# A change to a kernel

A Trainium2 kernel in raw Bass. Each change is traced through the code before it is run; then its result is given, and at the end why.

## The inputs

From the reference program:

~~~python
D_MODEL = 1024
BATCH = 1
SEQ = 512
DEPTH = 2
CHUNK = 64
N_EVEN = (DEPTH + 1) // 2
N_ODD = DEPTH // 2
D_MIX = D_MODEL
D_A = D_MIX // 2
A_HEADS = 8
A_HEAD_DIM = D_A // A_HEADS
A_CONV = 4
LRU_C = 8.0
D_B = D_MIX // 2
B_GROUPS = 8
B_GROUP_DIM = D_B // B_GROUPS
SGU_BLOCK = 128
N_HEADS = 16
HEAD_DIM = D_MODEL // N_HEADS
N_PREV_CHUNKS = 8
BAND = (N_PREV_CHUNKS + 1) * CHUNK
MAX_REL = 256
N_REL = 2 * MAX_REL + 1
D_FF = 2752
FFN_CONV = 3
EPS = 1e-6
NEG_INF = -1e30
kernel_name = "hybrid_rglru_sgu_bandattn_convffn"
~~~

The reference program's inputs, by name, type and shape:

~~~text
x: float32 [1, 512, 1024]
norm_ab: float32 [1, 1024]
w_in_ab: float32 [1, 1024, 2048]
lru_conv_w: float32 [1, 4, 512]
lru_conv_b: float32 [1, 512]
lru_gate_r_w: float32 [1, 8, 64, 64]
lru_gate_r_b: float32 [1, 512]
lru_gate_i_w: float32 [1, 8, 64, 64]
lru_gate_i_b: float32 [1, 512]
lru_lambda: float32 [1, 512]
sgu_ln_g: float32 [1, 512]
sgu_ln_b: float32 [1, 512]
sgu_w: float32 [1, 8, 128, 128]
sgu_b: float32 [1, 8, 128]
w_out_ab: float32 [1, 1024, 1024]
norm_attn: float32 [1, 1024]
w_qkv: float32 [1, 1024, 3072]
rel_bias: float32 [1, 16, 513]
w_o: float32 [1, 1024, 1024]
norm_ffn: float32 [2, 1024]
ffn_w_up: float32 [2, 1024, 5504]
ffn_conv_w: float32 [2, 3, 5504]
ffn_conv_b: float32 [2, 5504]
ffn_w_down: float32 [2, 2752, 1024]
norm_final: float32 [1024]
~~~

## The kernel

This version passes the check below. Parts that the changes do not touch are left out, as marked.

~~~python
from contextlib import ExitStack
import numpy as np
import concourse.bass as bass
from concourse import mybir
F32 = mybir.dt.float32
F32R = mybir.dt.float32r
ACT = mybir.ActivationFunctionType
ALU = mybir.AluOpType
P = 128
D = 1024
T = 512
KT = D // P
# ... lines 13 to 22 left out
FF_TAIL = D_FF - FF_PAIRS * P
FF_KT = FF_PAIRS + 1
EPS = 1e-6
MASKED = 1e30
RAW = 6
RING = 3
UNIT = KT * P
FIRST = UNIT // 2
WARM_UP = 11
ROW = 2048
FIRST_LOADS = "w0 x0 w1 x1 x2 w2 x3 x4 w3 x5 x6 w4 x7 w5 w6 w7".split()
FIRST_SPLITS = "w0 x0 w1 x1 x2 w2 s0 x3 s1 x4 w3 s2 x5 s3 x6 w4 s4 x7 s5 w5 s6 s7 w6 w7".split()
FIRST_LOWS = "x0 x1 x2 x3 s1 x4 s2 x5 s3 x6 s4 x7 s5 s6 s7".split()
STAT_AT = KT - 3
U_AX, U_BU = 0, 9
U_BV, U_GATES = [4, 5, 7, 8], 6
U_AG, U_SGU = [13, 14, 16, 17], 15
U_OUT = 18
U_UP = [U_OUT + KT, 0]
U_DOWN = [U_UP[0] + 2 * FF_PAIRS + 1, 0]
U_QKV = U_DOWN[0] + 3 * KT
U_V = U_QKV
U_QK0 = U_V + 4
U_PAIR = U_QK0 + 2
U_LATE = U_PAIR + 3 * PAIRS - 3
U_WO = U_QKV + 3 * PAIRS
U_UP[1] = U_WO + KT
U_DOWN[1] = U_UP[1] + 2 * FF_PAIRS + 1
MT_ROW = KT // 2
U_ROWS = U_DOWN[1] + 3 * MT_ROW
UNITS = U_ROWS + FF_KT // 2
TURNS = UNITS // RAW - 3
DOWN_KT = [8, 8, FF_KT - 16]
N_NORMS = 5
C_GAIN = 0
C_FFN = C_GAIN + N_NORMS * KT
FFN_COLS = FF_KT * 8
C_LRU = C_FFN + 2 * FFN_COLS
N_PARAMS = C_LRU + MT_A * 8
EXT = T + P
EXT_CLIP = T - MAX_REL - 1
STAT_BANK = 7
MIX_BANKS = [0, 1, 2, 5]
BV_BANKS = [3, 4, 6, 7]
SQUARE_BANKS = [3, 4, 6]
ROOT_BANK, NEWTON_BANK = 3, 4
LAM_BANK = 6
WIDE_BANK = 3
DECAY_BANKS = [0, 2, 1, 5]
ROOT_BANKS = [2, 5]
AG_BANKS = [3, 5, 0, 1]
SGU_BANKS = [4, 6, 7]
OUT_AHEAD = 2
WO_AHEAD = 5
LATE_READY = PAIRS // 2 - 1
LATE_ORDER = [2, 3, 0, 1, 4, 5]
LATE_STEPS = [(m, k) for m in LATE_ORDER for k in range(PAIRS // 2 - 1)] + [(m, PAIRS // 2 - 1) for m in range(6)]
LATE_STEPS += [(m, k) for m in range(6, 8) for k in range(PAIRS // 2)]
LATE_ENDS = {LATE_STEPS[n][0]: n // KT + 1 for n in range(KT - 1, 4 * KT, KT) if LATE_STEPS[n][1] == PAIRS // 2 - 1}
UP_BANKS = [0, 1, 2, 5, 6, 7]
CONV_BANKS = [3, 4]
ATT_PROJ_BANKS = [0, 1]
SCORE_BANKS = [[2, 3], [4, 5], [6, 7]]
Q_AHEAD = 5
AV_AFTER_K = (4, 5)
EARLY = PAIRS // 2
V_BANKS = [0, 2, 5, 6]
LATE_AV_BANKS = [6, 3]
LATE_SQUARE_BANK = 6
LATE_SPLITS = {1: 2, 4: 3}
LATE_SCORE_BANKS = [[2, 0], [4, 5], [6, 7]]
LATE_TR_BANKS = [2, 0, 4, 3, 6]
FIRST_QK_BANKS = [1, 3]
SPARE_BANKS = [6, 3, 7]
ROW_BANKS = [0, 1, 2, 5]
PART_BANK = 6
SCALE_BANK = 3
TURN_BANK = 4
TT = T // P
ROW_SPLIT = 16
AV_BANKS = [2, 4]
EARLY_AV_BANKS = [6, 5]
LAST_AV_BANKS = [7, 5]
EARLY_BANKS = [2, 4]
LAST_EARLY_BANKS = [1, 3, 1, 7]
RES_BANKS = [[6, 2] + [3, 4] * 3, [3, 4] * 4, [1, 7, 2, 0, 4, 5, 3, 7], [3, 4] * 4]
Y_ORDER = [0, 1, 4, 5, 6, 7, 2, 3]
SGU_FILL = [range(0, 3), range(3, 6), range(6, KT)]
SCORE_GROUPS = [[(3, 0)], [(2, 0), (0, 384)], [(1, 0)]]
SCORE_STEPS = [(hh, i) for hh in range(2) for group in SCORE_GROUPS for i, _ in group]
P_OFF = [0, 128, 384, 768]
P_COLS = 1280
TR_GROUPS = [[(hh, i, j) for i, j in blocks] for hh in range(2)
             for blocks in ([(0, 0), (1, 0), (2, 0), (3, 0)], [(1, 1), (2, 1), (3, 1), (3, 3)])]
TR_GROUPS.append([(hh, i, 2) for hh in range(2) for i in (2, 3)])
TR_BANKS = [2, 4, 3, 5, 6]
TR_EACH = len(TR_GROUPS)
KEY_OFF = [0, 512, 1024, 896]
TURNED_AT = [0, 4, 7, 9]
QUARTER = P_COLS // 4
FIRST_UNROLLED, LAST_UNROLLED = 15 * RAW, 22 * RAW
class Steps:
    def __init__(self, sem):
        self.sem, self.n, self.turn, self.per = sem, 0, None, 0
    def enter(self, turn, per):
        self.turn, self.per, self.at = turn, per, self.n
    def leave(self, turns):
        assert self.n - self.at == self.per, (self.n - self.at, self.per)
        self.n, self.turn = self.at + turns * self.per, None
    def value(self):
        return self.n if self.turn is None else self.turn * self.per + self.n
def trunk(nc, x_in, weights, params, rel_rev, ln_g, ln_b, sgu_b, gain_row, out):
    ctx = ExitStack()
    with ctx:
        def persistent(name, shape, dt):
            return ctx.enter_context(nc.sbuf_tensor(name, shape, dt))
        def sem(name):
            return ctx.enter_context(nc.semaphore(name))
        par = persistent("par", [P, N_PARAMS], F32)
        persistent("pad", [P, -(-nc.sbuf_base // ROW) * ROW // 4 - nc.sbuf_base // 4], F32)
        x = persistent("x", [P, KT, T], F32)
        xh_at = nc.sbuf_base
        xh = persistent("xh", [P, KT, T], F32R)
        blocks = nc.alloc_sbuf_tensor_at("blocks", [P, MT_ROW, (TT - 1) * P], F32, offset=xh_at)
        x_rows = nc.alloc_sbuf_tensor_at("x_rows", [P, MT_ROW, (TT - 1) * P], F32, offset=xh_at + MT_ROW * (TT - 1) * P * 4)
        xl_at = nc.sbuf_base
        xl = persistent("xl", [P, KT, T], F32R)
        rows_out = nc.alloc_sbuf_tensor_at("rows_out", [P, TT + 2, T], F32, offset=xl_at)
        gain_rows = rows_out[:, TT + 1]
# ... lines 152 to 214 left out
        with ExitStack() as phase:
# ... lines 216 to 223 left out
            pth = att_mem("pth", [P, 2, P_COLS], F32R)
            ptl_at = nc.sbuf_base
            ptl = att_mem("ptl", [P, 2, P_COLS], F32R)
            pt = nc.alloc_sbuf_tensor_at("pt", [P, 2, P_COLS], F32, offset=ptl_at)
            p_sb_at = nc.sbuf_base
            p_sb = att_mem("p_sb", [P, 2, P_COLS], F32)
# ... lines 230 to 234 left out
            p_blocks = [att_mem("p_blocks0", [P, 4, QUARTER], F32),
                        nc.alloc_sbuf_tensor_at("p_blocks1", [P, 4, QUARTER], F32, offset=p_sb_at)]
# ... lines 237 to 239 left out
        p_d = nc.dram_tensor("p_scratch", (2, P, P_COLS), F32).ap()
# ... lines 241 to 271 left out
        qkv_out, qk_hi, qk_lo, score_mm, score_out, exp_done, p_norm = (
            sem(n) for n in ("qkv_out", "qk_hi", "qk_lo", "score_mm", "score_out", "exp_done", "p_norm"))
        ptr_mm, ptr_hi, ptr_lo, av_mm, o_half, o_sum, o_hi, o_lo, rsum_inv = (
            sem(n) for n in ("ptr_mm", "ptr_hi", "ptr_lo", "av_mm", "o_half", "o_sum", "o_hi", "o_lo", "rsum_inv"))
        p_turned, p_hi, p_lo, ql_pool = (sem(n) for n in ("p_turned", "p_hi", "p_lo", "ql_pool"))
        p_stored, p_in = ([sem(f"{n}{hh}") for hh in range(2)] for n in ("p_stored", "p_in"))
# ... lines 278 to 280 left out
        def gain(norm, m):
            return par[:, bass.ds(m + (C_GAIN + norm * KT), 1)] if not isinstance(m, int) \
# ... lines 283 to 285 left out
        def tile_of(buf, m):
            return buf[:, m] if isinstance(m, int) else buf[:, bass.ds(m, 1), :]
# ... lines 288 to 314 left out
        def vw_count(c, n):
            return 4 * c + [0, 2, 1, 3][n] + 1 if c < EARLY else 4 * EARLY + 2 * (c - EARLY) + n + 1
        def v_part(group, n, part):
            heads = vo[:, EARLY * group:EARLY * group + EARLY].rearrange("p c a t -> p (c a) t")
            return heads[:, :, HD * (2 * n + part):HD * (2 * n + part) + HD]
        def by_head(v):
            return v.rearrange("p (h d) -> p h d", d=HD)
        def transposed(buf, t):
            if t == TR_EACH - 1:
                return buf[:, :, 1024:1280]
            return buf[:, t // 2, 512 * (t % 2):512 * (t % 2) + 512]
        def transposed_bank(c, t):
            src = bank[tr_bank(c, t)][:]
            return src.rearrange("p (h n) -> p h n", h=2) if t == TR_EACH - 1 else src
        def out_columns(t):
            return bass.AP(out.tensor, P * t, [[MT_ROW * (T - P), P], [T - P, MT_ROW], [1, P]])
        def out_rows(t):
            return bass.AP(out.tensor, D // 2 * (T - P + P * t), [[T, P], [1, T]])
        def tokens(t):
            return slice(P * t, P * t + P)
        def gelu_of_u(m):
            return {0: axp[:, 0, 0:T], MT_A - 1: gu[:]}.get(m, bank[MIX_BANKS[m]][:])
        block = ctx.enter_context(nc.Block())
        @block.sync
        def _(sp):
            def load_unit(c, turn=0):
                n = c + RAW * turn
                if c >= RAW or not isinstance(turn, int):
                    sp.wait_ge(w_lo, n - (RAW - 1))
                at = weights[n] if isinstance(n, int) else weights[bass.ds(n, 1)].rearrange("u p c -> (u p) c")
                sp.dma_start(raw[:, c % RAW, :], at).then_inc(raw_in[c % RAW], 16)
            sp.dma_start(par[:, 0:C_FFN], params[:, 0:C_FFN]).then_inc(gains_in, 16)
            def load_chunk(k):
                unit, odd = divmod(k, 2)
                part = slice(FIRST * odd, FIRST * odd + FIRST)
                sp.dma_start(raw[:, unit, part], weights[unit, :, part]).then_inc(raw_in[unit] if odd else half_in[unit], 16)
            def load_x(m):
                sp.dma_start(x[:, m], x_in[m]).then_inc(x_in_sem[m], 16)
            for step in FIRST_LOADS:
                (load_x if step[0] == "x" else load_chunk)(int(step[1]))
            sp.dma_start(par[:, C_FFN:C_LRU], params[:, C_FFN:C_LRU]).then_inc(par_in, 16)
            for c in range(U_BV[0], RAW):
                load_unit(c)
            sp.dma_start(relt[:], rel_rev).then_inc(rel_in, 16)
            sp.dma_start(lng[:], bass.AP(ln_g.tensor, 0, [[0, P], [1, D_A]])).then_inc(ln_in, 16)
            sp.dma_start(lnb[:], bass.AP(ln_b.tensor, 0, [[0, P], [1, D_A]])).then_inc(ln_in, 16)
            for half in range(2):
                sp.dma_start(sgb[half * 64:half * 64 + 64],
                             bass.AP(sgu_b.tensor, half * P, [[0, 64], [2 * P, GROUPS // 2], [1, P]])
                             ).then_inc(ln_in, 16)
            for c in range(RAW, 2 * RAW + 3):
                load_unit(c)
            sp.wait_ge(ext_done, 1)
            sp.dma_start(ext_d, ext[:]).then_inc(ext_out, 16)
            load_unit(2 * RAW + 3)
            sp.wait_ge(ext_out, 16)
            sp.dma_start(bias_d, bass.AP(ext_d.tensor, P - 1, [[EXT, HEADS], [-1, P], [1, T]])).then_inc(bias_out, 16)
            for c in range(2 * RAW + 4, 3 * RAW):
                load_unit(c)
            sp.wait_ge(bias_out, 16)
            sp.wait_ge(maskt_done, 1)
            sp.dma_start(bias_d[:, 0:CHUNK, T - CHUNK:T].rearrange("h p c -> p h c"), maskt[:]).then_inc(mask_out, 16)
            def store_blocks(c, hh):
                sp.wait_ge(p_turned, 10 * (2 * c + hh) + 10)
                sp.wait_ge(p_in[hh], 64 * c)
                sp.dma_start(p_d[hh], p_blocks[hh][:].rearrange("p b n -> p (b n)")).then_inc(p_stored[hh], 16)
            def load_turned(c, hh):
                sp.wait_ge(p_stored[hh], 16 * c + 16)
                sp.wait_ge(av_mm, 2 * c)
                for b in range(4):
                    sp.dma_start(pt[32 * b:32 * b + 32, hh].rearrange("p (a n) -> p a n", a=4),
                                 bass.AP(p_d.tensor, hh * P * P_COLS + b * QUARTER,
                                         [[P_COLS, 32], [32 * P_COLS, 4], [1, QUARTER]])).then_inc(p_in[hh], 16)
            with sp.Fori(0, FIRST_UNROLLED // RAW - 3) as turn:
                for c in range(3 * RAW, 4 * RAW):
                    load_unit(c, turn)
            n = FIRST_UNROLLED
            for c in range(PAIRS - 1):
                while n < first_unit(c + 1) + RAW:
                    load_unit(n)
                    n += 1
                store_blocks(c, 0)
                store_blocks(c, 1)
                load_turned(c, 0)
                load_turned(c, 1)
            for c in range(n, LAST_UNROLLED):
                load_unit(c)
            with sp.Fori(LAST_UNROLLED // RAW - 3, TURNS - 1) as turn:
                for c in range(3 * RAW, 4 * RAW):
                    load_unit(c, turn)
            sp.wait_ge(w_used, U_DOWN[1])
            sp.dma_start(gain_rows, bass.AP(gain_row.tensor, D // 2, [[0, P], [1, D // 2]])).then_inc(gain_in, 16)
            sp.wait_ge(blocks_done, MT_ROW)
            for c in range(RAW * (TURNS + 2), UNITS):
                load_unit(c)
                n = c - RAW * (TURNS + 2)
                for i in range(4 if n < 8 and n % 2 == 0 else 0):
                    q = n // 2
                    from_blocks = blocks[32 * i:32 * i + 32].rearrange("p b (t c) -> p (b t) c", c=P)
                    to_rows = x_rows[32 * q:32 * q + 32].rearrange("p b (t c) -> p (b t) c", c=P)
                    sp.dma_start(to_rows[:, :, 32 * i:32 * i + 32], from_blocks[:, :, 32 * q:32 * q + 32]
                                 ).then_inc(x_rows_in, 16)
            for t in range(TT):
                if t == 2:
                    for n in range(2):
                        sp.wait_ge(out_dve, 3 + n)
                        sp.dma_start(out_columns(n), x[:, 0:MT_ROW, tokens(n)]).then_inc(out_done, 16)
                if t == 3:
                    sp.wait_ge(out_dve, 6)
                    sp.dma_start(out_columns(2), x[:, 0:MT_ROW, tokens(2)]).then_inc(out_done, 16)
                sp.wait_ge(out_dve, [1, 2, 5, 7][t])
                sp.dma_start(out_rows(t), rows_out[:, t]).then_inc(out_done, 16)
            sp.wait_ge(out_done, 16 * 8)
        @block.gpsimd
        def _(pool):
            steps = Steps(pool_step)
            def link(ins):
                ins.then_inc(pool_step, 1)
                steps.n += 1
                pool.wait_ge(pool_step, steps.value())
            def split_lo(c, turn=0):
                pool.wait_ge(w_hi, c + 1 + RAW * turn)
                low, high = (w[:, c % RING].rearrange("p k c -> p (k c)") for w in (wl, wh))
                nc.gpsimd.tensor_tensor(low[:, 0:FIRST], raw[:, c % RAW, 0:FIRST], high[:, 0:FIRST], ALU.subtract
                                        ).then_inc(w_half, 1)
                nc.gpsimd.tensor_tensor(low[:, FIRST:], raw[:, c % RAW, FIRST:], high[:, FIRST:],
                                        ALU.subtract).then_inc(w_lo, 1)
            nc.gpsimd.memset(eps, EPS).then_inc(const_done, 1)
            nc.gpsimd.memset(idle, 0.0).then_inc(const_done, 1)
            nc.gpsimd.memset(mean_w, 1.0 / D).then_inc(const_done, 1)
            nc.gpsimd.memset(mean_mat[:].bitcast(F32), 1.0 / D).then_inc(const_done, 1)
            link(nc.gpsimd.memset(ident[:], 0.0))
            nc.gpsimd.affine_select(out=ident[:], in_=ident[:], compare_op=ALU.not_equal, fill=1.0, base=0,
                                    pattern=[[-1, P]], channel_multiplier=1).then_inc(ident_done, 1)
            def chunk_lo(k):
                unit, odd = divmod(k, 2)
                part = slice(FIRST * odd, FIRST * odd + FIRST)
# ... lines 452 to 507 left out
            def p_split_lo(c, hh):
                for n in range(2):
                    pool.wait_ge(p_hi, 4 * c + 2 * hh + n + 1)
                    at = slice(2 * QUARTER * n, 2 * QUARTER * n + 2 * QUARTER)
                    nc.gpsimd.tensor_tensor(ptl[:, hh, at], pt[:, hh, at], pth[:, hh, at], ALU.subtract).then_inc(p_lo, 1)
# ... lines 513 to 536 left out
        def _(act):
# ... lines 538 to 580 left out
            def preload(func, at=None):
                nc.scalar.activation(idle2 if at is None else idle_mix[:, at:at + 1], idle, func)
# ... lines 583 to 755 left out
                def down(mm, turn):
                    for u in range(3):
                        split_hi(base + 3 * mm + u + 3, turn)
                    act.wait_ge(x_ready, stage * KT + mm + 1 + 2 * turn)
                    norm_tile(stage + 1, mm + 2 * turn, mm)
                with act.Fori(0, MT_ROW // 2 if layer else KT // 2) as turn:
                    for mm in range(2):
                        down(mm, turn)
                if layer == 0:
                    wide_statistics(stage + 1, U_V + 3)
                    preload(ACT.Exp)
                    split_hi(U_QK0)
            residual_tiles(U_OUT, 0)
            ffn(0)
            act.wait_ge(mask_out, 16)
            def load_bias(c):
                if c >= 2:
                    act.wait_ge(score_out, 8 * (c - 1))
                act.dma_start(bias[:, c % 2], bias_d[2 * c:2 * c + 2].rearrange("h p t -> p h t")
                              ).then_inc(bias_in[c % 2], 16)
            def split_first_v(n):
                if n == 0:
                    act.wait_ge(col_done, 2)
                if n < 3:
                    act.wait_ge(v_mm, n + 1)
                else:
                    act.wait_ge(w_used, U_V + 4)
                nc.scalar.activation(v_part(0, n, 0), by_head(bank[V_BANKS[n]][:]), ACT.Copy,
                                     scale=rstd_col[:, n:n + 1]).then_inc(v_hi_done, 1)
            def split_second_v(n):
                act.wait_ge(vw_out, vw_count(EARLY - 1, n))
                nc.scalar.activation(v_part(1, n, 0), by_head(v_sum[:, n]), ACT.Copy).then_inc(v_hi_done, 1)
            def split_qk(c, which):
                act.wait_ge(qkv_out, 2 * c + which + 1)
                nc.scalar.activation((kh if which else qh)[:], (k_sb if which else q_sb)[:],
                                     ACT.Copy).then_inc(qk_hi, 1)
            def exponentials(c, hh):
                for n, i in ((n, i) for n, (h, i) in enumerate(SCORE_STEPS) if h == hh):
                    act.wait_ge(score_out, 8 * c + n + 1)
                    blk = p_sb[:, hh, P_OFF[i]:P_OFF[i] + P * (i + 1)]
                    nc.scalar.activation(blk, blk, ACT.Exp, scale=-1.0, bias=neg_min[:, 4 * hh + i:4 * hh + i + 1],
                                         accum_out=psums[:, 4 * hh + i:4 * hh + i + 1]).then_inc(exp_done, 1)
            def split_transposed(c, t):
                if t == 0 and c >= 1:
                    act.wait_ge(av_mm, 2 * c)
                act.wait_ge(ptr_mm, t + 1)
                nc.scalar.activation(transposed(pth, t), transposed_bank(c, t), ACT.Copy).then_inc(ptr_hi, 1)
            def half_o(c, hh):
                act.wait_ge(av_mm, 2 * c + hh + 1)
                half, other = slice(HD * hh, HD * hh + HD), slice(HD * (1 - hh), HD * (1 - hh) + HD)
                if hh == 0 and c >= 1:
                    act.wait_ge(o_lo, c)
                nc.scalar.activation(o_sb[half], bank[av_bank(c, hh)][other, :], ACT.Copy).then_inc(o_half, 1)
            def split_o(c):
                act.wait_ge(o_sum, 2 * c + 2)
                nc.scalar.activation(oh[:, c], o_sb[:], ACT.Copy).then_inc(o_hi, 1)
            def normalise(c, hh):
                act.wait_ge(rsum_inv, 2 * c + hh + 1)
                for h, i in SCORE_STEPS:
                    if h == hh:
                        blk = p_sb[:, hh, P_OFF[i]:P_OFF[i] + P * (i + 1)]
                        nc.scalar.activation(blk, blk, ACT.Copy, scale=psums[:, 4 * hh + i:4 * hh + i + 1]
                                             ).then_inc(p_norm, 1)
            def p_split_hi(c, hh):
                act.wait_ge(p_in[hh], 64 * c + 64)
                if c:
                    act.wait_ge(av_mm, 2 * c)
                for n in range(2):
                    at = slice(2 * QUARTER * n, 2 * QUARTER * n + 2 * QUARTER)
                    nc.scalar.activation(pth[:, hh, at], pt[:, hh, at], ACT.Copy).then_inc(p_hi, 1)
            def attend(c):
                unit = split_unit(c)
                load_bias(c + 1)
                exponentials(c, 0)
                normalise(c, 0)
                exponentials(c, 1)
                normalise(c, 1)
                split_qk(c + 1, 0)
                split_hi(unit)
                if c in AV_AFTER_K:
                    split_hi(unit + 1)
                    split_qk(c + 1, 1)
                    if c == EARLY:
                        for n in range(4):
                            split_second_v(n)
                if c:
                    half_o(c - 1, 0)
                    half_o(c - 1, 1)
                if c not in AV_AFTER_K:
                    split_hi(unit + 1)
                if c:
                    split_o(c - 1)
                if c not in AV_AFTER_K:
                    split_qk(c + 1, 1)
                p_split_hi(c, 0)
                if c != EARLY and c != PAIRS - 2:
                    split_hi(unit + 2)
                p_split_hi(c, 1)
                if c == PAIRS - 2:
                    split_hi(unit + 2)
            def attend_last(c):
                unit = split_unit(c)
                for hh in range(2):
                    exponentials(c, hh)
                    normalise(c, hh)
                half_o(c - 1, 0)
                half_o(c - 1, 1)
                split_transposed(c, 0)
                split_o(c - 1)
                split_hi(unit)
                for t in range(1, TR_EACH):
                    split_transposed(c, t)
                split_hi(unit + 1)
                half_o(c, 0)
                half_o(c, 1)
                split_o(c)
                split_hi(unit + 2)
                split_hi(unit + 3)
            load_bias(0)
            split_hi(U_QK0 + 1)
            for n in range(4):
                split_first_v(n)
            split_hi(U_PAIR)
            split_qk(0, 0)
            split_hi(U_PAIR + 1)
            split_qk(0, 1)
            split_hi(U_PAIR + 2)
            for c in range(PAIRS - 1):
                attend(c)
            attend_last(PAIRS - 1)
            for m in range(KT):
                act.wait_ge(x_ready, 2 * KT + m + 1)
                norm_hi(3, m)
                act.wait_ge(x_acc, 3 * KT + m)
                nc.scalar.activation(bank[LATE_SQUARE_BANK][:], x[:, m], ACT.Square).then_inc(x_sq, 1)
                if m in LATE_SPLITS:
                    split_hi(U_UP[1] - 1 + LATE_SPLITS[m])
            wide_statistics(3, U_UP[1] + 3)
            ffn(1)
            for c in range(U_ROWS + 3, UNITS):
                split_hi(c)
            nc.scalar.activation(idle2, idle, ACT.Abs_reciprocal_sqrt, bias=eps)
            act.wait_ge(part_done, 1)
            for t in range(TT):
                if t < TT - 1:
                    act.wait_ge(row_add, t + 1)
                else:
                    act.wait_ge(row_mm, t + 1)
                nc.scalar.activation(sq[:, 0], bank[ROW_BANKS[t]][:], ACT.Square, accum_out=row_sums[:, t:t + 1]
                                     ).then_inc(row_sq, 1)
                act.wait_ge(row_sq, t + 1)
                nc.scalar.activation(root[:, t:t + 1], row_sums[:, t:t + 1], ACT.Abs_reciprocal_sqrt,
                                     scale=1.0 / D, bias=part_eps[:, t:t + 1]).then_inc(root_done, 1)
            act.wait_ge(turned, 1)
            act.wait_ge(col_done, 2 + TT)
            nc.scalar.activation(rows_out[:, TT], bank[TURN_BANK][:], ACT.Copy, scale=rstd_col[:, TT - 1:TT]
                                 ).then_inc(out_act, 1)
            act.wait_ge(out_act, 1)
            act.dma_start(out_rows(TT), rows_out[:, TT]).then_inc(out_done, 16)
        @block.vector
        def _(dve):
            steps = Steps(dve_step)
            def link(ins):
                ins.then_inc(dve_step, 1)
                steps.n += 1
                dve.wait_ge(dve_step, steps.value())
            stt = nc.vector.scalar_tensor_tensor
            tt = nc.vector.tensor_tensor
            ts = nc.vector.tensor_scalar
# ... lines 925 to 937 left out
            def inverse_root(stat, at, t=None, first=None):
                r, t, start = rstd_col[:, at], newt[:, at] if t is None else t, root[:, at]
# ... lines 940 to 1129 left out
            def ffn(layer):
# ... lines 1131 to 1133 left out
                def conv(t, turn, u, c, at):
# ... lines 1135 to 1137 left out
                    tap = [par[:, bass.ds(at + k, 1)] if not isinstance(at, int) else par[:, at + k:at + k + 1]
# ... lines 1139 to 1143 left out
                with dve.Fori(0, FF_PAIRS // 3) as turn:
                    steps.enter(turn, 12)
                    for j in range(3):
# ... lines 1147 to 1154 left out
                        tt(al[:, bass.ds(pair, 1), :], up[:].rearrange("p (a t) -> p a t", a=1),
                           ah[:, bass.ds(pair, 1), :], ALU.subtract).then_inc(act_lo[layer], 1)
# ... lines 1157 to 1165 left out
                   ALU.subtract).then_inc(act_lo[layer], 1)
                if layer:
                    dve.wait_ge(w_used, U_DOWN[1])
                    for b in range(MT_ROW):
                        nc.vector.transpose(blocks[:, b], x[:, MT_ROW + b, 0:P * (TT - 1)]).then_inc(blocks_done, 1)
                stage = 1 + 2 * layer
                base_d = U_DOWN[layer]
                def down(mm, turn):
                    m = mm + 2 * turn
                    dve.wait_ge(w_used, base_d + 3 * mm + 3 + RAW * turn)
                    xm = tile_of(x, m)
                    ps = bank[RES_BANKS[stage][mm]][:]
                    tt(xm, xm, ps if isinstance(m, int) else ps.rearrange("p (a t) -> p a t", a=1),
                       ALU.add).then_inc(x_ready, 1)
                    norm_tile(stage + 1, m, mm)
                with dve.Fori(0, MT_ROW // 2 if layer else KT // 2) as turn:
                    for mm in range(2):
                        down(mm, turn)
                if layer == 0:
                    wide_statistics(stage + 1)
            residual_tiles(U_OUT, 0)
            ffn(0)
            def qk_evacuate(c, which):
                dve.wait_ge(w_used, (unit_k if which else unit_q)(c) + 1)
                if c >= 1:
                    if which == 0 and c > 1:
                        dve.wait_ge(ql_pool, c - 1)
                    else:
                        dve.wait_ge(qk_lo, c + which)
                ps = bank[proj_bank(c, which)]
                if which == 0:
                    stt(q_sb[:], ps[:], -(HD ** -0.5), rstd[:], ALU.mult, ALU.mult).then_inc(qkv_out, 1)
                else:
                    tt(k_sb[:], ps[:], rstd[:], ALU.mult).then_inc(qkv_out, 1)
            def qk_split_lo(c, which):
                dve.wait_ge(qk_hi, 2 * c + which + 1)
                hi, lo = (kh, kl) if which else (qh, ql)
                tt(lo[:], (k_sb if which else q_sb)[:], hi[:], ALU.subtract).then_inc(qk_lo, 1)
            def first_v_lo(n):
                dve.wait_ge(v_hi_done, n + 1)
                stt(v_part(0, n, 1), by_head(bank[V_BANKS[n]][:]), rstd_col[:, n:n + 1], v_part(0, n, 0),
                    ALU.mult, ALU.subtract).then_inc(v_lo_done, 1)
            def second_v_lo(n):
                dve.wait_ge(v_hi_done, 4 + n + 1)
                tt(v_part(1, n, 1), by_head(v_sum[:, n]), v_part(1, n, 0), ALU.subtract).then_inc(v_lo_done, 1)
            def vw_evacuate(c, n):
                if n < (3 if c < EARLY else 1):
                    dve.wait_ge(vw_mm, 3 * c + n + 1 if c < EARLY else 3 * EARLY + c - EARLY + 1)
                else:
                    dve.wait_ge(w_used, unit_vw(c) + 1)
                ps = bank[vw_bank(c, n)][:]
                if c >= EARLY:
                    m = 2 * (c - EARLY) + n
                    ins = tt(x[:, m], x[:, m], ps, ALU.add)
                elif c == 0:
                    ins = ts(v_sum[:, n], ps, rstd_col[:, n:n + 1], None, ALU.mult)
                else:
                    dve.wait_ge(vw_out, vw_count(c - 1, n))
                    ins = stt(v_sum[:, n], ps, rstd_col[:, n:n + 1], v_sum[:, n], ALU.mult, ALU.add)
                ins.then_inc(vw_out, 1)
            def scores(c, g, hh):
                if g == 0 and hh == 0:
                    dve.wait_ge(bias_in[c % 2], 16 * (c // 2 + 1))
                    if c:
                        dve.wait_ge(p_stored[1], 16 * c)
                dve.wait_ge(score_mm, 6 * c + 2 * g + hh + 1)
                nc.vector.memset(gate_word[:, 3 * hh + g:3 * hh + g + 1], 0.0)
                for i, col in SCORE_GROUPS[g]:
                    n = P * (i + 1)
                    nc.vector.tensor_tensor_reduce(
                        out=p_sb[:, hh, P_OFF[i]:P_OFF[i] + n],
                        in0=bank[score_bank(c, g, hh)][:, col:col + n], in1=bias[:, c % 2, hh, T - n:T],
                        scale=1.0, scalar=3.0e38, op0=ALU.add, op1=ALU.min,
                        accum_out=neg_min[:, 4 * hh + i:4 * hh + i + 1]).then_inc(score_out, 1)
            def inverse_sums(c, hh):
                dve.wait_ge(exp_done, 8 * c + 4 * hh + 4)
                r = psums[:, 4 * hh:4 * hh + 4]
                nc.vector.reciprocal(r, r).then_inc(rsum_inv, 1)
            def turn_p(c, hh):
                dve.wait_ge(p_norm, 8 * c + 4 * hh + 4)
                if c:
                    dve.wait_ge(p_stored[hh], 16 * c)
                if hh:
                    dve.wait_ge(p_turned, 10 * (2 * c + hh))
                for i in range(4):
                    for j in range(i + 1):
                        at = 32 * (TURNED_AT[j] + i - j)
                        blk = p_sb[:, hh, P_OFF[i] + P * j:P_OFF[i] + P * j + P].rearrange("p (b c) -> p b c", b=4)
                        nc.vector.transpose(p_blocks[hh][:, :, at:at + 32], blk).then_inc(p_turned, 1)
            def transposed_split_lo(c, t):
                dve.wait_ge(ptr_hi, t + 1)
                tt(transposed(ptl, t), transposed_bank(c, t), transposed(pth, t), ALU.subtract).then_inc(ptr_lo, 1)
            def o_add(c, hh):
                dve.wait_ge(o_half, 2 * c + hh + 1)
                half = slice(HD * hh, HD * hh + HD)
                tt(o_sb[half], bank[av_bank(c, hh)][half, :], o_sb[half], ALU.add).then_inc(o_sum, 1)
            def o_split_lo(c):
                dve.wait_ge(o_hi, c + 1)
                tt(ol[:, c], o_sb[:], oh[:, c], ALU.subtract).then_inc(o_lo, 1)
            def all_scores(c):
                for g in range(3):
                    scores(c, g, 0)
                scores(c, 0, 1)
                inverse_sums(c, 0)
                scores(c, 1, 1)
                scores(c, 2, 1)
            def attend(c):
                all_scores(c)
                qk_evacuate(c + 1, 0)
                inverse_sums(c, 1)
                if c < EARLY:
                    vw_evacuate(c, 0)
                if c == EARLY + 1:
                    second_v_lo(2)
                    second_v_lo(3)
                turn_p(c, 0)
                if c == EARLY:
                    qk_evacuate(c + 1, 1)
                turn_p(c, 1)
                if c < EARLY:
                    vw_evacuate(c, 2)
                    vw_evacuate(c, 1)
                    vw_evacuate(c, 3)
                elif c > EARLY:
                    vw_evacuate(c - 1, 0)
                    vw_evacuate(c - 1, 1)
                if c in AV_AFTER_K:
                    if c > EARLY:
                        qk_evacuate(c + 1, 1)
                    qk_split_lo(c + 1, 1)
                    if c == EARLY:
                        second_v_lo(0)
                if c:
                    o_add(c - 1, 0)
                    o_add(c - 1, 1)
                if c not in AV_AFTER_K:
                    qk_evacuate(c + 1, 1)
                if c and c != PAIRS - 2:
                    o_split_lo(c - 1)
                if c == EARLY:
                    second_v_lo(1)
                if c not in AV_AFTER_K:
                    qk_split_lo(c + 1, 1)
                if c == PAIRS - 2:
                    o_split_lo(c - 1)
            def attend_last(c):
                vw_evacuate(PAIRS - 2, 0)
                all_scores(c)
                inverse_sums(c, 1)
                vw_evacuate(PAIRS - 2, 1)
                o_add(c - 1, 0)
                o_add(c - 1, 1)
                transposed_split_lo(c, 0)
                o_split_lo(c - 1)
                for t in range(1, 3):
                    transposed_split_lo(c, t)
                vw_evacuate(PAIRS - 1, 0)
                for t in range(3, TR_EACH):
                    transposed_split_lo(c, t)
                vw_evacuate(PAIRS - 1, 1)
                o_add(c, 0)
                o_add(c, 1)
                o_split_lo(c)
            for n in range(4):
                first_v_lo(n)
            for which in range(2):
                qk_evacuate(0, which)
                qk_split_lo(0, which)
            for c in range(PAIRS - 1):
# ... lines 1335 to 1399 left out
        def _(pe):
# ... lines 1401 to 1404 left out
            def tiles(dst, unit, ks, first, last, src=(None, None)):
                mh, ml = src
                slot = unit % RING
                for n, k in enumerate(ks):
# ... lines 1409 to 1469 left out
            def first_part(part, k, m):
                slot, at = k // 2 % RING, 4 * (k % 2) + m
                return nc.tensor.matmul(bank[MIX_BANKS[m]][:], (wl if part == "w" else wh)[:, slot, at],
# ... lines 1473 to 1580 left out
            def residual_start(unit, banks, src, order, ready):
                for b in range(OUT_AHEAD):
                    pe.wait_ge(w_lo, unit + b + 1)
                    for n, k in enumerate(order[:-1]):
# ... lines 1585 to 1640 left out
            def row_product(t, kt):
# ... lines 1642 to 1644 left out
                dst, at = bank[ROW_BANKS[t]][:], tokens(t)
                nc.tensor.matmul(dst, ah[:, kt, at], high, start=kt == 0 and t < TT - 1, stop=False)
                if kt < FF_PAIRS:
                    nc.tensor.matmul(dst, al[:, kt, at], high, start=False, stop=False)
                return nc.tensor.matmul(dst, ah[:, kt, at], low, start=False, stop=kt == FF_KT - 1)
# ... lines 1650 to 1758 left out
            def late_output(m, ks):
                for k in ks:
                    n = LATE_STEPS.index((m, k))
                    unit, at = U_LATE + 1 + n // KT, n % KT
                    if at == 0:
                        pe.wait_ge(w_half, unit + 1)
                    if at == FIRST // P:
                        pe.wait_ge(w_lo, unit + 1)
                    ins = product(bank[RES_BANKS[2][m]][:], wh[:, unit % RING, at], wl[:, unit % RING, at],
                                  oh[:, EARLY + k], ol[:, EARLY + k], k == 0, k == EARLY - 1)
                    if at == KT - 1:
# ... lines 1770 to 1772 left out
            def scores(c):
                pe.wait_ge(qk_lo, c + 2)
                if c == 0:
                    pe.wait_ge(v_lo_done, 4)
                for g in range(3):
                    if g < 2 and 2 <= c <= EARLY:
                        pe.wait_ge(o_sum, 2 * c - 3 + g)
                    if g == 1 and c > EARLY:
                        pe.wait_ge(o_sum, 2 * c - 2)
                    if g == 0 and c >= 1:
                        pe.wait_ge(ql_pool, c)
                        pe.wait_ge(vw_out, 4 * c if c <= EARLY else 4 * EARLY + 2 * (c - EARLY - 1))
                    for n, (i, col) in enumerate(SCORE_GROUPS[g]):
                        keys = P * (i + 1)
                        for q, k, start, stop in ((qh, kh, True, False), (qh, kl, False, False), (ql, kh, False, True)):
                            for hh in range(2):
                                rows = slice(HD * hh, HD * hh + HD)
                                ins = nc.tensor.matmul(bank[score_bank(c, g, hh)][:, col:col + keys],
                                                       q[rows, P * i:P * i + P], k[rows, 0:keys],
                                                       start=start, stop=stop)
                                if stop and n == len(SCORE_GROUPS[g]) - 1:
                                    ins.then_inc(score_mm, 1)
            def transpose_p(c):
                pe.wait_ge(score_out, 8 * c + 8)
                for t, blocks in enumerate(TR_GROUPS):
                    if t == 3:
                        pe.wait_ge(vw_out, vw_count(c - 1, 1))
                    if t in (0, 2):
                        pe.wait_ge(p_norm, 8 * c + 2 * t + 4)
                    for n, (hh, i, j) in enumerate(blocks):
                        ins = nc.tensor.transpose(bank[tr_bank(c, t)][:, P * n:P * n + P],
                                                  p_sb[:, hh, P_OFF[i] + P * j:P_OFF[i] + P * j + P], ident[:])
                    ins.then_inc(ptr_mm, 1)
            def weighted_v(c):
                pe.wait_ge(v_lo_done, 4 if c < EARLY else 8)
                pe.wait_ge(p_lo, 4 * c + 4)
                for hh in range(2):
                    pe.wait_ge(score_out, 8 * c + 9 + 2 * hh if c < EARLY - 1 else 8 * c + 16)
                    dst = bank[av_bank(c, hh)][:].rearrange("p (i a t) -> p a i t", i=4, a=4)
                    for j in range(4):
                        v = vo[:, c, hh, P * j:P * j + P]
                        for p in (pth, ptl):
                            at = slice(TURNED_AT[j], TURNED_AT[j] + 4 - j)
                            turned_p = p[:, hh].rearrange("p (a n t) -> p a n t", a=4, t=32)[:, :, at]
# ... lines 1817 to 1819 left out
            def weighted_v_last(c):
                pe.wait_ge(ptr_lo, TR_EACH)
                for hh in range(2):
                    for j in range(4):
                        v = vo[:, c, hh, P * j:P * j + P]
                        at = slice(KEY_OFF[j], KEY_OFF[j] + T - P * j)
                        nc.tensor.matmul(bank[av_bank(c, hh)][:, P * j:T], v, pth[:, hh, at], start=j == 0, stop=False)
                        ins = nc.tensor.matmul(bank[av_bank(c, hh)][:, P * j:T], v, ptl[:, hh, at],
# ... lines 1828 to 1834 left out
            for c in range(PAIRS - 1):
                scores(c)
# ... lines 1837 to 1843 left out
                if c in AV_AFTER_K:
# ... lines 1845 to 1855 left out
            scores(c)
# ... lines 1857 to 1885 left out
def pack_weights(w_in, gate_r, gate_i, sgu_w, w_out, w_qkv, w_o, w_up, w_down):
# ... lines 1887 to 1889 left out
    for g, w in enumerate((gate_r, gate_i)):
        for m in range(MT_A):
            for half in range(2):
                at = slice(64 * half, 64 * half + 64)
                gates[0, at, g * MT_A + m, at] = w[2 * m + half]
# ... lines 1895 to 1964 left out
~~~

## The check

Each version is built for the chip and then run in the instruction-level simulator with its race detector on. The run must end, and the outputs must be finite and agree with the reference within bounds. A version can fail by a data race, a semaphore race, a deadlock, NaN or inf, wrong values, a read of memory that it has not written, or a refusal by the build. The simulator fills memory that was never written with NaN and refuses most reads of bytes that still belong to an earlier tile.

## Change 1, to the kernel above

~~~diff
--- before.py
+++ after.py
@@ -84,7 +84,7 @@
 ATT_PROJ_BANKS = [0, 1]
 SCORE_BANKS = [[2, 3], [4, 5], [6, 7]]
 Q_AHEAD = 5
-AV_AFTER_K = (4, 5)
+AV_AFTER_K = (1, 2, 3, 4, 5)
 EARLY = PAIRS // 2
 V_BANKS = [0, 2, 5, 6]
 LATE_AV_BANKS = [6, 3]
~~~

### Trace

1. The diff has one hunk. `AV_AFTER_K` grows from (4, 5) to (1, 2, 3, 4, 5). No tensor, bank list, shape or semaphore is renamed. The constant is read in ACT's `attend`, in DVE's `attend` and in PE's pair loop (`if c in AV_AFTER_K:`, body left out). The calls it moves touch `k_sb`, `kh`, `kl`, `o_sb`, the projection and AV banks, and `qkv_out`, `qk_hi`, `qk_lo`, `av_mm`, `o_half`, `o_sum`, `o_hi` and `o_lo`.

2. Constants. `EARLY = PAIRS // 2`; with N_HEADS = 16 taken two per pair, PAIRS is 8 and EARLY is 4. `LATE_READY` and the 2-per-pair output tiles agree with that. The newly affected trips are c = 1, 2, 3, all below EARLY.

3. ACT, trip c = 1. The old order was `half_o(0, 0)`, `half_o(0, 1)`, `split_hi(unit + 1)`, `split_o(0)`, `split_qk(2, 1)`. The new order is `split_hi(unit + 1)`, `split_qk(2, 1)`, both `half_o`, then `split_o(0)`. Each call still occurs exactly once: the second `split_hi(unit + 1)` and the second `split_qk` sit under `if c not in AV_AFTER_K`. `if c == EARLY` keeps `split_second_v` at c = 4. ACT's call counts are therefore unchanged.

4. DVE, trip c = 1. The calls run `all_scores(1)`, `qk_evacuate(2, 0)`, `inverse_sums(1, 1)`, `vw_evacuate(1, 0)`, `turn_p(1, 0)`. Then `if c == EARLY: qk_evacuate(c + 1, 1)` is false, since 1 is not 4. `turn_p(1, 1)` and three `vw_evacuate` calls follow. Next comes `if c in AV_AFTER_K:`, now true, and inside it `if c > EARLY: qk_evacuate(c + 1, 1)` is false. `qk_split_lo(2, 1)` is issued. After the two `o_add` calls, `if c not in AV_AFTER_K: qk_evacuate(c + 1, 1)` is false too.

5. Is `qk_evacuate(2, 1)` called by any path? Its three call sites inside `attend` need c == 4, c > 4 within the tuple, or c outside the tuple. For c = 1, 2, 3 none holds. The call before the loop, `qk_evacuate(0, which)`, covers pair 0 only. Under the old tuple, c = 1 took the third site, while c = 4 took the first and c = 5 the second. K's evacuation for pairs 2, 3 and 4 is thus gone.

6. Count of `qkv_out`, whose increments are the two `.then_inc(qkv_out, 1)` in `qk_evacuate`. Before the loop: 2. Trip 0 (0 is outside the tuple) adds `(1, 0)` and `(1, 1)`: 4. Trip 1 adds `(2, 0)`: 5. ACT's `split_qk(2, 0)` waits for 2*2 + 0 + 1 = 5 and passes. ACT's `split_qk(2, 1)` waits for 2*2 + 1 + 1 = 6. The value stays at 5 until DVE reaches a later `qk_evacuate`.

7. Can DVE reach a later one, such as `qk_evacuate(3, 0)` in trip 2, and raise the count to 6 by accident? First it must pass `qk_split_lo(2, 1)`, which has `dve.wait_ge(qk_hi, 6)`. `qk_hi` is incremented by ACT's `split_qk`: 2 for pair 0, 2 for pair 1, 1 for `(2, 0)`, so 5. The sixth increment belongs to `split_qk(2, 1)`, the instruction behind ACT's wait in step 6. ACT waits on DVE for `qkv_out` 6 and DVE waits on ACT for `qk_hi` 6. The Trainium skill's PSUM page calls the ScalarE and VectorE queues strict FIFO, so nothing later on either stream gets past.

8. Could another engine supply the missing increment? A projection is read from PSUM, which the skill's PSUM page says GpSimd cannot access; the left-out Pool lines carry `ql_pool` by name, and the printed `qkv_out` increments are on DVE alone. PE's `scores(2)` needs `qk_lo` at 4. That may already be met, but the PE cannot evacuate a bank. SP then stalls on `w_lo`, as ACT's `split_hi` calls stop.

9. Does something fail earlier? At c = 1 the PE also takes the K-first branch, whose body (lines 1845 to 1855) is left out, so its bank order against `half_o(0, ·)` and `weighted_v(0)` cannot be read. On the ACT and DVE side, `o_sb` keeps its chain: `half_o` waits on `av_mm`, `o_add` on `o_half`, `split_o` on `o_sum`. Those instructions come after the blocked waits in trip 1 and are never issued. A PSUM conflict in trip 1 is possible but nothing printed shows one.

10. Weighing. The missing `qk_evacuate(2, 1)` is certain on every schedule and stops ACT and DVE in the second trip of the attention loop, before any K of pair 2 could be read stale. An unseen bank race is only a possibility. The forecast is a hang: ACT on `qkv_out` ≥ 6, DVE on `qk_hi` ≥ 6.

Verdict before the run: it deadlocks (chance of passing: 2 in 100).

### Result

The version deadlocked.

~~~text
DeadlockException: Deadlock detected!
simulate(): machine quiescent with 25 timeline(s) still parked — deadlock:
  core 0 I-1516: parked on SemWait { wait: SyncWait { sync_type: semaphore, id: 212, ant_name: Some("qkv_out"), wait_mode: sem_ge_imm, wait_value: Some(6), wait_reg: None }, receive_overhead_ns: 8 }
  core 0 I-266: parked on SemWait { wait: SyncWait { sync_type: semaphore, id: 136, ant_name: Some("w_lo"), wait_mode: sem_ge_imm, wait_value: Some(108), wait_reg: None }, receive_overhead_ns: 0 }
  core 0 I-3062: parked on SemWait { wait: SyncWait { sync_type: semaphore, id: 213, ant_name: Some("qk_hi"), wait_mode: sem_ge_imm, wait_value: Some(6), wait_reg: None }, receive_overhead_ns: 7 }
  core 0 I-5737: parked on SemWait { wait: SyncWait { sync_type: semaphore, id: 214, ant_name: Some("qk_lo"), wait_mode: sem_ge_imm, wait_value: Some(4), wait_reg: None }, receive_overhead_ns: 12 }
[cut]
~~~

## Trying a fix

Step 5 found the fault: `qk_evacuate(2, 1)` has no call site, hence ACT's `qkv_out` 6 and DVE's `qk_hi` 6; `qk_lo` 4 fits PE's `scores(2)`. The repair must evacuate K before `qk_split_lo` in trips 1 to 3; after the `vw_evacuate` calls keeps that order.

~~~diff
--- before.py
+++ after.py
@@ -1291,5 +1291,5 @@
                     vw_evacuate(c - 1, 1)
                 if c in AV_AFTER_K:
-                    if c > EARLY:
+                    if c != EARLY:
                         qk_evacuate(c + 1, 1)
                     qk_split_lo(c + 1, 1)
~~~

Each of trips 1 to 3 again evacuates K exactly once, so `qkv_out` reaches 6 in trip 1 and ACT can raise `qk_hi` to 6; trip 4 keeps its own earlier call. DVE's wait in the failed run shows the trip's `vw_evacuate` calls had completed. The remaining risk is the unprinted PE branch: its order of K, `weighted_v` and banks 2 and 4 may have been written only for pairs 4 and 5. Chance of passing: 85 in 100.

The patched version passed the check.

The pass confirms that trips 1 to 3 lacked only K's evacuation on DVE. The patch cures the fault and keeps the K-first order for all five pairs, giving up no part of the change. The forecast's worry about PE's branch was a guess at left-out lines, and the pass bears out no conflict there; the patched version was not run on a chip. Widening the earlier `if c == EARLY:` call instead is untested.

## Why change 1 failed

The deciding rule comes from the code: a `wait_ge` passes only if the increments that it counts are issued, and each of two in-order engines here waits for an increment that stands behind the other's wait. Before the change, trips 1 to 3 reached the call under `if c not in AV_AFTER_K:`. A chip would hang too, since the hang page of the Trainium skill names an unsatisfiable set of semaphore waits as a cause of kernel hangs; not run.

The trace in hindsight. The forecast was right. Step 5 decided it by testing the three call sites in `attend` for c = 1, 2, 3; steps 6 and 7 then gave the counts that the message prints. Step 8 is loose on one point: of `qk_lo` at 4 it says "That may already be met". The count is 2 from pair 0 and 1 from `qk_split_lo(1, 1)`, so 3, and the message shows that wait parked. Its forecast of a stall on `w_lo` is borne out. Step 2 infers `PAIRS` = 8, whose definition is left out; the waits for 6 and 4 would be the same for any `EARLY` above 1, so they do not test it. Step 9's doubt about the PE lines left out is settled for the check: the patched version runs that branch for c = 1 to 3 to the end, with no conflict reported.

To carry over. When a tuple that selects a branch is widened, check for each new member that every call moved out of the other branch is still reached, including calls guarded inside the branch by a second constant, here `EARLY`.
